# A change to a kernel

A Trainium2 kernel in Tile. Each change is traced through the code before it is run; then its result is given, and at the end why.

## The inputs

From the reference program:

~~~python
D_MODEL = 1024
BATCH = 1
SEQ = 1024
DEPTH = 1
DEC_BATCH = 8
DEC_SEQ = 1
PAST_LEN = 8192
PAGE_SIZE = 128
EXPAND = 2
D_MIX = EXPAND * D_MODEL
W_A = D_MIX // 2
W_B = D_MIX - W_A
CONV_WIDTH = 31
B_HEADS = 8
B_HEAD_DIM = W_B // B_HEADS
CHUNK = 128
D_IN = 3 * W_A + 3 * W_B
EPS = 1e-6
kernel_name = "hybrid_conv_chunkgmlp_decode_step"
_first_inputs = setup_inputs
_narrow_inputs = setup_inputs
~~~

The reference program's inputs, by name, type and shape:

~~~text
x_prompt: float32 [1, 1024, 1024]
x_sample: float32 [8, 1, 1024]
state_conv: float32 [1, 8, 30, 1024]
norm_g: float32 [1, 1024]
w_in: float32 [1, 1024, 6144]
conv_w: float32 [1, 31, 1024]
conv_b: float32 [1, 1024]
a_ln_g: float32 [1, 1024]
a_ln_b: float32 [1, 1024]
b_ln_g: float32 [1, 1024]
b_ln_b: float32 [1, 1024]
w_s: float32 [1, 8, 128, 128]
b_s: float32 [1, 8, 128]
w_out: float32 [1, 2048, 1024]
final_g: float32 [1024]
~~~

## The kernel

This version passes the check below.

~~~python
from collections import deque
from contextlib import ExitStack
import concourse.bass as bass
import concourse.tile as tile
from concourse import mybir
from concourse._compat import with_exitstack
from concourse.masks import make_identity
F32 = mybir.dt.float32
F32R = mybir.dt.float32r
AF = mybir.ActivationFunctionType
ALU = mybir.AluOpType
D = 1024
NP_ = 1024
NS = 8
NT = NP_ + NS
KT = 8
NG = 3
GW = NT // NG
WD = (128, 128, GW - 256)
CW = 31
H = CW - 1
EPS = 1e-6
WARM = 11
LAG = 2
PEWAIT = 2.5
UB = 4256
@with_exitstack
def body(ctx, tc, x_p, x_s, xT, w_in, w_out, state, stateT, conv_w, vecs, wsT, w00, b_s,
         yT, csT, cs_s, cv_p, cv_s):
    nc = tc.nc
    cpool = ctx.enter_context(tc.tile_pool(name="cpool", bufs=1))
    pool = ctx.enter_context(tc.tile_pool(name="pool", bufs=1))
    psp = ctx.enter_context(tc.tile_pool(name="psp", bufs=8, space=bass.MemoryType.PSUM))
    def U(shape, name, dt=F32):
        return pool.tile(shape, dt, tag="u", name=name, bufs=16)
    def BIG(shape, name, dt=F32):
        return pool.tile(shape, dt, tag="big", name=name, bufs=9)
    def HW(name):
        return pool.tile([128, KT, 2, GW], F32R, tag="hw", name=name, bufs=3)
    def MS(name):
        return psp.tile([128, 512], F32, tag="bank", name=name)
    def ZP(name):
        return [MS(f"{name}_{g}") for g in range(NG)]
    def C(shape, name, dt=F32):
        return cpool.tile(shape, dt, name=name)
    V = nc.vector
    A = nc.scalar
    T = nc.tensor
    G = nc.gpsimd
    ident = C([128, 128], "ident")
    make_identity(nc, ident)
    ones_m = C([128, 128], "ones_m")
    G.memset(ones_m, 1.0 / D)
    nhalf = C([128, 16], "nhalf")
    G.memset(nhalf, -0.5)
    vec = C([128, 7, 8], "vec")
    cw = C([128, 8, CW], "cw")
    w00t = C([8, 8], "w00t")
    dW = C([8, 8, 8], "dW")
    csmp = C([128, 8, 8], "csmp")
    small = C([128, 40], "small")
    st6 = C([128, 8, 4, 6], "st6")
    st6s = C([8, 2, 6], "st6s")
    mv = C([128, 9, 2], "mv")
    rs = C([128, 3, 9], "rs")
    CB, AG, AB, BG, BB, NGC, FG = range(7)
    est = {"pe": 0.0, "dve": 0.0}
    def dve(c):
        est["dve"] = max(est["dve"], est["pe"]) + c
    fill = deque()
    def pump(margin=1.0):
        while fill and est["dve"] < est["pe"] + margin:
            kind, cost, fn = fill[0]
            if kind == "pe" and margin < 1e8 and est["pe"] < est["dve"] + PEWAIT:
                return
            fill.popleft()
            fn()
            if kind == "pe":
                est["pe"] += cost
            else:
                dve(cost)
    steps = []
    a_k = [("gl", "val")]
    def pair(k):
        steps.extend([("gl", k), ("val", k)])
    def bpair(h):
        steps.extend([("bg", h), ("bu", h)])
    pair(0)
    for q in range(4):
        steps.extend([("v", 2 * q), ("v", 2 * q + 1)])
        pair(q + 1)
    bpair(0); pair(5); bpair(1); pair(6); bpair(2); pair(7)
    for h in range(3, 8):
        bpair(h)
    steps.extend(("ag", k) for k in range(8))
    N_IN = len(steps)
    steps.extend(("o", (g, half, nt)) for g in range(NG) for half in (1, 0) for nt in range(8))
    base = {"val": 0, "gl": 8, "ag": 16, "bu": 24, "v": 32, "bg": 40}
    NST = len(steps)
    wr, wh, wl = {}, {}, {}
    def load_w(s):
        if s < NST:
            kind, k = steps[s]
            wr[s] = U([128, KT * 128], f"wr{s}")
            src = w_out[k[1], k[2]] if kind == "o" else w_in[base[kind] + k]
            nc.sync.dma_start(wr[s], src.rearrange("p k n -> p (k n)"))
    def split_w(s):
        if s < NST:
            r = wr.pop(s)
            wh[s] = U([128, KT * 128], f"wh{s}", F32R)
            A.activation(wh[s], r, AF.Copy)
            wl[s] = U([128, KT * 128], f"wl{s}", F32R)
            V.tensor_tensor(out=wl[s], in0=r, in1=wh[s], op=ALU.subtract)
            dve(1.15)
    hx = [HW(f"hx{g}") for g in range(NG)]
    xt = {}
    def load_x(i):
        g, c = divmod(i, 3)
        n = WD[c]
        r = g * GW + 128 * c
        xt[i] = U([n, D], f"x{i}")
        if i < 8:
            nc.sync.dma_start(xt[i], x_p[r:r + n, :])
        else:
            nc.sync.dma_start(xt[i][:n - NS, :], x_p[r:, :])
            nc.sync.dma_start(xt[i][n - NS:, :], x_s)
    def rstd_x(i):
        n = WD[i % 3]
        junk = U([n, D], f"xj{i}") if i < 3 else xjunk[:n]
        A.activation(junk, xt[i], AF.Square, accum_out=small[:n, i:i + 1])
        V.tensor_scalar(out=small[:n, 10 + i:11 + i], in0=small[:n, i:i + 1], scalar1=1.0 / D,
                        scalar2=EPS, op0=ALU.mult, op1=ALU.add)
        G.tensor_tensor(out=small[:n, 20 + i:21 + i], in0=small[:n, 10 + i:11 + i],
                        in1=nhalf[:n, :1], op=ALU.pow)
        return small[:n, 20 + i:21 + i]
    xg = {}
    def load_xg(g, q):
        n = 3 if q < 2 else 2
        xg[g, q] = U([128, 3, GW], f"xg{g}_{q}")
        nc.sync.dma_start(xg[g, q][:, :n, :],
                          xT[384 * q:384 * q + 128 * n, g * GW:(g + 1) * GW].rearrange("(t p) s -> p t s", p=128))
    xr = {}
    def bcast_x(g):
        p = MS(f"xr{g}")
        for c, n in enumerate(WD):
            i = 3 * g + c
            T.matmul(p[:, 128 * c:128 * c + n], lhsT=small[:n, 20 + i:21 + i].to_broadcast([n, 128]),
                     rhs=ident[:n, :n], start=True, stop=True)
            xt.pop(i)
        xr[g] = p[:, :GW]
    def prep_x(g, q):
        n = 3 if q < 2 else 2
        t = xg.pop((g, q))
        for k in range(n):
            V.scalar_tensor_tensor(out=t[:, k, :], in0=t[:, k, :], scalar=vec[:, NGC, 3 * q + k:3 * q + k + 1],
                                   in1=xr[g], op0=ALU.mult, op1=ALU.mult)
        xg[g, q] = t
        A.activation(hx[g][:, 3 * q:3 * q + n, 0, :], t[:, :n, :], AF.Copy)
    def low_x(g, q):
        n = 3 if q < 2 else 2
        t = xg.pop((g, q))
        hv = hx[g][:, 3 * q:3 * q + n, 0, :]
        V.tensor_tensor(out=hx[g][:, 3 * q:3 * q + n, 1, :], in0=t[:, :n, :], in1=hv, op=ALU.subtract)
    zp = {}
    def mm(s, kts, groups, out=None):
        for kt in kts:
            cs = slice(kt * 128, kt * 128 + 128)
            for (w, e, first, last) in ((wh[s], 0, kt == 0, False), (wh[s], 1, False, False),
                                        (wl[s], 0, False, kt == KT - 1)):
                for g in groups:
                    T.matmul(zp[s][g][:, :GW], lhsT=w[:, cs], rhs=hx[g][:, kt, e, :],
                             start=first, stop=last)
                    est["pe"] += 0.1434
    def done_mm(s):
        wh.pop(s)
        wl.pop(s)
    sig, apad, cc, bg_t, t2, sgt = {}, {}, {}, {}, {}, {}
    vn = {}
    mixb = {}
    vs_ = {}
    Ssum = [None]
    def get_c(k):
        if k // 2 not in cc:
            cc[k // 2] = BIG([128, 2, NT], f"c{k // 2}")
        return cc[k // 2][:, k % 2, :]
    def conv_items(k):
        ap = apad[k]
        st = {}
        def start():
            c = get_c(k)
            st["c"] = c
            st["b"] = U([128, NP_], f"accb{k}")
            A.activation(c[:, :NP_], ap[:, 0:NP_], AF.Identity, scale=cw[:, k, 0:1],
                         bias=vec[:, CB, k:k + 1])
            A.activation(st["b"], ap[:, 1:1 + NP_], AF.Copy, scale=cw[:, k, 1:2])
            V.scalar_tensor_tensor(out=c[:, NP_:], in0=ap[:, H + NP_:H + NT], scalar=cw[:, k, H:CW],
                                   in1=csmp[:, k, :], op0=ALU.mult, op1=ALU.add)
        fill.append(("dve", 0.1, start))
        def tap(j):
            def f():
                o = st["c"][:, :NP_] if j % 2 == 0 else st["b"]
                V.scalar_tensor_tensor(out=o, in0=ap[:, j:j + NP_], scalar=cw[:, k, j:j + 1],
                                       in1=o, op0=ALU.mult, op1=ALU.add)
            return f
        for j in range(2, CW):
            fill.append(("dve", 1.2, tap(j)))
        def fin():
            c = st["c"]
            V.tensor_tensor(out=c[:, :NP_], in0=c[:, :NP_], in1=st["b"], op=ALU.add)
            apad.pop(k)
        fill.append(("dve", 1.15, fin))
        def acc():
            if k == 0:
                return
            if k == 1:
                Ssum[0] = U([128, NT], "ssum")
                V.tensor_tensor(out=Ssum[0], in0=get_c(0), in1=get_c(1), op=ALU.add)
            else:
                V.tensor_tensor(out=Ssum[0], in0=Ssum[0], in1=get_c(k), op=ALU.add)
        fill.append(("dve", 1.15 if k else 0.0, acc))
    ln = {}
    def ln_items():
        def mean():
            ln["m"] = U([128, NT], "lnmean")
            for g in range(NG):
                p = MS(f"lnm{g}")
                T.matmul(p[:, :GW], lhsT=ones_m, rhs=Ssum[0][:, g * GW:(g + 1) * GW], start=True, stop=True)
                A.activation(ln["m"][:, g * GW:(g + 1) * GW], p[:, :GW], AF.Copy)
            ln["q"] = U([128, NT], "lnq")
        fill.append(("pe", 1.8, mean))
        def cen(k):
            def f():
                c = get_c(k)
                V.tensor_tensor(out=c, in0=c, in1=ln["m"], op=ALU.subtract)
                if k == 0:
                    A.activation(ln["q"], c, AF.Square)
                else:
                    ln["s", k] = U([128, NT], f"lns{k}")
                    A.activation(ln["s", k], c, AF.Square)
            return f
        def qacc(k):
            def f():
                V.tensor_tensor(out=ln["q"], in0=ln["q"], in1=ln.pop(("s", k)), op=ALU.add)
            return f
        for k in range(8):
            fill.append(("dve", 1.15, cen(k)))
            if k >= 2:
                fill.append(("dve", 1.15, qacc(k - 1)))
        fill.append(("dve", 1.15, qacc(7)))
        def var():
            p = MS("lnv")
            for c in range(9):
                n = 128 if c < 8 else NS
                T.matmul(p[:n, c:c + 1], lhsT=ln["q"][:, 128 * c:128 * c + n], rhs=ones_m[:, :1],
                         start=True, stop=True)
            V.tensor_scalar(out=rs[:, 0, :8], in0=p[:, :8], scalar1=EPS, scalar2=None, op0=ALU.add)
            V.tensor_scalar(out=rs[:NS, 0, 8:9], in0=p[:NS, 8:9], scalar1=EPS, scalar2=None, op0=ALU.add)
            G.tensor_tensor(out=rs[:, 1, :8], in0=rs[:, 0, :8], in1=nhalf[:, :8], op=ALU.pow)
            G.tensor_tensor(out=rs[:NS, 1, 8:9], in0=rs[:NS, 0, 8:9], in1=nhalf[:NS, :1], op=ALU.pow)
            est["dve"] = max(est["dve"], est["pe"]) + 4.0
        fill.append(("pe", 2.0, var))
        def bc():
            ln["r"] = U([128, NT], "lnr")
            for q in range(3):
                p = MS(f"lnb{q}")
                w = 512 if q < 2 else NS
                for c in range(4 * q, min(4 * q + 4, 9)):
                    n = 128 if c < 8 else NS
                    o = 128 * (c - 4 * q)
                    T.matmul(p[:, o:o + n], lhsT=rs[:n, 1, c:c + 1].to_broadcast([n, 128]),
                             rhs=ident[:n, :n], start=True, stop=True)
                A.activation(ln["r"][:, 512 * q:512 * q + w], p[:, :w], AF.Copy)
            est["dve"] = max(est["dve"], est["pe"]) + 2.5
        fill.append(("pe", 2.0, bc))
        def nrm(k):
            def f():
                c = get_c(k)
                V.tensor_tensor(out=c, in0=c, in1=ln["r"], op=ALU.mult)
                A.activation(c, c, AF.Silu, scale=vec[:, AG, k:k + 1], bias=vec[:, AB, k:k + 1])
                ln["a", k] = True
            return f
        for k in range(8):
            fill.append(("dve", 1.15, nrm(k)))
    def v_transposes(k, vt):
        j, e = divmod(k, 2)
        if k == 0:
            vs_["t"] = U([NS, D], "vsm")
        vsm = vs_["t"]
        if e == 0:
            vn[j] = BIG([128, 8, 256], f"vn{j}")
        def part(q):
            def f():
                p = MS(f"vp{k}_{q}")
                if q < 2:
                    pv = p.rearrange("p (c d) -> p c d", c=4)
                    for c in range(4):
                        t0 = 128 * (4 * q + c)
                        T.transpose(pv[:, c, :], vt[:, t0:t0 + 128], ident)
                    A.activation(vn[j][:, 4 * q:4 * q + 4, 128 * e:128 * e + 128], pv, AF.Copy)
                else:
                    T.transpose(p[:NS, :128], vt[:, NP_:], ident)
                    A.activation(vsm[:, 128 * k:128 * k + 128], p[:NS, :128], AF.Copy)
                est["pe"] += 0.44
            return f
        return [part(0), part(1), part(2)]
    def v_stats(j):
        nc.sync.dma_start(cv_p[:, 256 * j:256 * j + 256], vn[j][:, 7, :])
        for c in range(8):
            V.bn_stats(st6[:, c, j, :], vn[j][:, c, :])
        dve(8 * 0.35)
    def v_aggr():
        nc.sync.dma_start(cv_s, vs_["t"])
        for c in range(8):
            V.bn_aggr(mv[:, c, :], st6[:, c, :, :])
        for q in range(2):
            V.bn_stats(st6s[:, q, :], vs_["t"][:, 512 * q:512 * q + 512])
        V.bn_aggr(mv[:NS, 8, :], st6s)
        dve(4.0)
        for (n, a, b) in ((128, 0, 8), (NS, 8, 9)):
            V.tensor_scalar(out=rs[:n, 0, a:b], in0=mv[:n, a:b, 1], scalar1=EPS, scalar2=None, op0=ALU.add)
            G.tensor_tensor(out=rs[:n, 1, a:b], in0=rs[:n, 0, a:b], in1=nhalf[:n, :b - a], op=ALU.pow)
        for (n, a, b) in ((128, 0, 8), (NS, 8, 9)):
            V.scalar_tensor_tensor(out=rs[:n, 2, a:b], in0=mv[:n, a:b, 0], scalar=-1.0, in1=rs[:n, 1, a:b],
                                   op0=ALU.mult, op1=ALU.mult)
    def v_norm(j, queue):
        def one(c):
            return lambda: A.activation(vn[j][:, c, :], vn[j][:, c, :], AF.Identity, scale=rs[:, 1, c:c + 1],
                                        bias=rs[:, 2, c:c + 1])
        queue.extend(one(c) for c in range(8))
        if j == 0:
            queue.append(lambda: A.activation(vs_["t"], vs_["t"], AF.Identity, scale=rs[:NS, 1, 8:9], bias=rs[:NS, 2, 8:9]))
    def gate_head(h):
        j, e = divmod(h, 2)
        t = U([128, NT], f"t2_{h}")
        t2[h] = t
        def part(q):
            def f():
                p = MS(f"gp{h}_{q}")
                if q < 2:
                    pv = p.rearrange("p (c d) -> p c d", c=4)
                    for c in range(4):
                        T.matmul(pv[:, c, :], lhsT=vn[j][:, 4 * q + c, 128 * e:128 * e + 128],
                                 rhs=wst[:, h, :], start=True, stop=True)
                    V.scalar_tensor_tensor(
                        out=t[:, 512 * q:512 * q + 512].rearrange("p (c d) -> p c d", c=4), in0=pv,
                        scalar=vec[:, BG, h:h + 1], in1=cg[:, h:h + 1, :].to_broadcast([128, 4, 128]),
                        op0=ALU.mult, op1=ALU.add)
                    dve(0.65)
                    est["pe"] += 0.87
                else:
                    T.matmul(p[:, :NS], lhsT=vs_["t"][:, 128 * h:128 * h + 128], rhs=dW[:, h, :],
                             start=True, stop=True)
                    V.scalar_tensor_tensor(
                        out=t[:, NP_:], in0=p[:, :NS], scalar=vec[:, BG, h:h + 1],
                        in1=cg[:, h, 0:1].to_broadcast([128, NS]), op0=ALU.mult, op1=ALU.add)
                    dve(0.15)
                    est["pe"] += 0.22
            return f
        return [part(0), part(1), part(2)]
    def evac(s):
        kind, k = steps[s]
        z = [b[:, :GW] for b in zp.pop(s)]
        def act(t, func):
            for g in range(NG):
                A.activation(t[:, g * GW:(g + 1) * GW], z[g], func)
        def mul(out, t):
            for g in range(NG):
                V.tensor_tensor(out=out[:, g * GW:(g + 1) * GW], in0=z[g], in1=t[:, g * GW:(g + 1) * GW], op=ALU.mult)
            dve(1.3)
        if kind == "gl":
            sig[k] = U([128, NT], f"sig{k}")
            act(sig[k], AF.Sigmoid)
            return []
        if kind == "val":
            ap = U([128, H + NT], f"apad{k}")
            apad[k] = ap
            V.memset(ap[:, :H], 0.0)
            mul(ap[:, H:], sig.pop(k))
            conv_items(k)
            if k == 7:
                ln_items()
            nc.sync.dma_start(csT[128 * k:128 * k + 128, :], ap[:, NP_:])
            return []
        if kind == "v":
            vt = U([128, NT], f"vt{k}")
            act(vt, AF.Copy)
            out = v_transposes(k, vt)
            if k % 2:
                out.append(lambda: v_stats(k // 2))
            if k == 7:
                out.append(v_aggr)
            return out
        if kind == "bg":
            bg_t[k] = U([128, NT], f"sgb{k}")
            act(bg_t[k], AF.Silu)
            return gate_head(k)
        if kind == "bu":
            g = bg_t.pop(k)
            mul(g, g)
            if k % 2 == 0:
                mixb[k // 2] = BIG([128, 2, NT], f"mb{k // 2}")
            V.tensor_tensor(out=mixb[k // 2][:, k % 2, :], in0=g, in1=t2.pop(k), op=ALU.mult)
            dve(1.15)
            return []
        if kind == "ag":
            sgt[k] = U([128, NT], f"sga{k}")
            act(sgt[k], AF.Silu)
            def fin():
                c = get_c(k)
                V.tensor_tensor(out=c, in0=c, in1=sgt.pop(k), op=ALU.mult)
            fill.append(("dve", 1.15, fin))
            return []
    m_ = {}
    yt = {}
    osq = {}
    po = {}
    def mixsrc(half, kt):
        return (mixb if half else cc)[kt // 2][:, kt % 2, :]
    def prep_m(g, half, kt):
        if kt == 0:
            m_[g, half] = HW(f"m{g}_{half}")
        m = m_[g, half]
        src = mixsrc(half, kt)[:, g * GW:(g + 1) * GW]
        A.activation(m[:, kt, 0, :], src, AF.Copy)
        V.tensor_tensor(out=m[:, kt, 1, :], in0=src, in1=m[:, kt, 0, :], op=ALU.subtract)
        dve(0.45)
    def mmo(s, kts):
        _, (g, half, nt) = steps[s]
        m = m_[g, half]
        z = po[g, nt]
        for kt in kts:
            cs = slice(kt * 128, kt * 128 + 128)
            for (w, e) in ((wh[s], 0), (wh[s], 1), (wl[s], 0)):
                T.matmul(z, lhsT=w[:, cs], rhs=m[:, kt, e, :], start=(half == 1 and kt == 0 and e == 0 and w is wh[s]),
                         stop=(half == 0 and kt == KT - 1 and w is wl[s]))
                est["pe"] += 0.1434
    def load_xr(g):
        for q in range(3):
            n = 3 if q < 2 else 2
            yt[g, q] = U([128, 3, GW], f"yt{g}_{q}")
            nc.sync.dma_start(yt[g, q][:, :n, :],
                              xT[384 * q:384 * q + 128 * n, g * GW:(g + 1) * GW].rearrange("(t p) s -> p t s", p=128))
    def evac_o(g, nt):
        y = yt[g, nt // 3][:, nt % 3, :]
        V.tensor_tensor(out=y, in0=po.pop((g, nt)), in1=y, op=ALU.add)
        if nt == 0:
            osq[g] = U([128, 3, GW], f"osq{g}")
        q = osq[g]
        A.activation(q[:, nt if nt < 2 else 2 - nt % 2, :], y, AF.Square)
        if 0 < nt < 7:
            V.tensor_tensor(out=q[:, 0, :], in0=q[:, 0, :], in1=q[:, 2 - nt % 2, :], op=ALU.add)
        dve(0.9)
    CH = ((0, 128), (128, 128), (256, GW - 256))
    def stat_o(g):
        p = MS(f"ov{g}")
        for c, (o, n) in enumerate(CH):
            for e in range(2):
                T.matmul(p[:n, c:c + 1], lhsT=osq[g][:, e, o:o + n], rhs=ones_m[:, :1], start=e == 0, stop=e == 1)
        V.tensor_scalar(out=rs[:, 0, 0:2], in0=p[:, 0:2], scalar1=EPS, scalar2=None, op0=ALU.add)
        V.tensor_scalar(out=rs[:CH[2][1], 0, 2:3], in0=p[:CH[2][1], 2:3], scalar1=EPS, scalar2=None, op0=ALU.add)
        G.tensor_tensor(out=rs[:, 1, 0:3], in0=rs[:, 0, 0:3], in1=nhalf[:, :3], op=ALU.pow)
    def bcast_o(g):
        p = MS(f"ob{g}")
        for c, (o, n) in enumerate(CH):
            T.matmul(p[:, o:o + n], lhsT=rs[:n, 1, c:c + 1].to_broadcast([n, 128]), rhs=ident[:n, :n],
                     start=True, stop=True)
        po[g, "r"] = p[:, :GW]
    def norm_o(g, nts):
        for nt in nts:
            y = yt[g, nt // 3][:, nt % 3, :]
            V.scalar_tensor_tensor(out=y, in0=y, scalar=vec[:, FG, nt:nt + 1], in1=po[g, "r"], op0=ALU.mult,
                                   op1=ALU.mult)
            def put(nt=nt, y=y):
                nc.sync.dma_start(yT[128 * nt:128 * nt + 128, g * GW:(g + 1) * GW], y)
            if g < 2:
                outq.append(put)
            else:
                put()
            dve(0.5)
    outq = deque()
    with tc.manual_schedule():
        load_x(0)
        load_x(1)
        load_x(2)
        load_w(0)
        nc.sync.dma_start(vec, vecs)
        load_x(3)
        load_x(4)
        load_x(5)
        load_w(1)
        load_xg(1, 0)
        load_xg(1, 1)
        load_xg(1, 2)
        warm = MS("warm")
        for _ in range(WARM):
            T.matmul(warm[:, :128], lhsT=ones_m, rhs=ident, start=True, stop=True)
        xjunk = U([128, D], "xjunk")
        dg = U([128, 3, 128], "dg")
        for i in range(3):
            r = rstd_x(i)
            n = WD[i]
            V.tensor_scalar(out=dg[:n, i, :n], in0=ident[:n, :n], scalar1=r, scalar2=None, op0=ALU.mult)
        split_w(0)
        def t0(kt):
            p = MS(f"xd{kt}")
            for i in range(3):
                n = WD[i]
                T.matmul(p[:, 128 * i:128 * i + n], lhsT=xt[i][:, 128 * kt:128 * kt + 128], rhs=dg[:n, i, :n],
                         start=True, stop=True)
            est["pe"] += 0.65
            A.activation(hx[0][:, kt, 0, :], p[:, :GW], AF.Copy, scale=vec[:, NGC, kt:kt + 1])
            V.scalar_tensor_tensor(out=hx[0][:, kt, 1, :], in0=p[:, :GW], scalar=vec[:, NGC, kt:kt + 1],
                                   in1=hx[0][:, kt, 0, :], op0=ALU.mult, op1=ALU.subtract)
        zp[0] = ZP("zp0")
        extra = {2: [lambda: rstd_x(3)], 3: [lambda: rstd_x(4)], 4: [lambda: rstd_x(5)], 5: [lambda: split_w(1)]}
        for kt in range(8):
            t0(kt)
            if kt >= LAG:
                mm(0, [kt - LAG], [0])
            for f in extra.get(kt, ()):
                f()
        for i in range(6, 9):
            load_x(i)
        for q in range(3):
            load_xg(2, q)
        load_w(2)
        nc.sync.dma_start(cw, conv_w)
        bcast_x(1)
        mm(0, range(8 - LAG, 8), [0])
        prep_x(1, 0)
        zp[1] = ZP("zp1")
        prep_x(1, 1)
        rstd_x(6)
        low_x(1, 0)
        mm(1, range(0, 8), [0])
        prep_x(1, 2)
        rstd_x(7)
        low_x(1, 1)
        mm(0, range(0, 3), [1])
        rstd_x(8)
        low_x(1, 2)
        mm(0, range(3, 6), [1])
        bcast_x(2)
        mm(0, range(6, 8), [1])
        prep_x(2, 0)
        prep_x(2, 1)
        low_x(2, 0)
        mm(1, range(0, 8), [1])
        prep_x(2, 2)
        low_x(2, 1)
        low_x(2, 2)
        mm(0, range(0, 8), [2])
        load_w(3)
        split_w(2)
        evac(0)
        done_mm(0)
        wst = U([128, 8, 128], "wst")
        nc.sync.dma_start(wst, wsT)
        nc.sync.dma_start(w00t, w00.to_broadcast([8, 8]))
        bsb = U([128, 8, 128], "bsb")
        nc.sync.dma_start(bsb, b_s.to_broadcast([128, 8, 128]))
        stt = BIG([128, 8, 8, H], "stt")
        nc.sync.dma_start(stt, stateT)
        mm(1, range(0, 8), [2])
        G.affine_select(out=wst, in_=wst, pattern=[[0, 8], [1, 128]], compare_op=ALU.is_ge, fill=0.0,
                        base=0, channel_multiplier=-1)
        V.tensor_tensor(out=stt, in0=stt, in1=cw[:, :, None, :H].to_broadcast([128, 8, 8, H]), op=ALU.mult)
        V.tensor_reduce(out=csmp, in_=stt, axis=mybir.AxisListType.X, op=ALU.add)
        V.tensor_tensor(out=csmp, in0=csmp, in1=vec[:, CB, :, None].to_broadcast([128, 8, 8]), op=ALU.add)
        V.tensor_tensor(out=dW, in0=ident[:8, None, :8].to_broadcast([8, 8, 8]),
                        in1=w00t[:, :, None].to_broadcast([8, 8, 8]), op=ALU.mult)
        dve(5.0)
        nc.sync.dma_start(cs_s, state[:, 1:, :])
        cg = U([128, 8, 128], "cg")
        def make_c():
            for q in range(2):
                p = MS(f"rsum{q}")
                T.matmul(p, lhsT=ones_m, rhs=wst[:, 4 * q:4 * q + 4, :], start=True, stop=True)
                est["pe"] += 0.86
                for e in range(4):
                    h = 4 * q + e
                    V.tensor_scalar(out=cg[:, h, :], in0=p[:, 128 * e:128 * e + 128],
                                    scalar1=vec[:, BB, h:h + 1], scalar2=float(D), op0=ALU.mult, op1=ALU.mult)
            V.tensor_tensor(out=cg, in0=cg, in1=bsb, op=ALU.add)
            dve(3.0)
        afill = deque()
        for s in range(2, N_IN):
            zp[s] = ZP(f"zp{s}")
            last = s == N_IN - 1
            if not last:
                mm(s, [0], range(NG))
            else:
                mm(s, range(0, 4), [0])
            work = list(evac(s - 1))
            done_mm(s - 1)
            if s == 2:
                work.append(make_c)
            load_w(s + 2)
            split_w(s + 1)
            if last:
                load_w(s + 3)
                split_w(s + 2)
            pump()
            if last:
                mm(s, range(4, 8), [0])
                for kt in range(8):
                    prep_m(0, 1, kt)
                for g in (1, 2):
                    mm(s, range(0, 4), [g])
                    pump()
                    mm(s, range(4, 8), [g])
                    pump()
                continue
            mm(s, [1], range(NG))
            pump()
            mm(s, [2], range(NG))
            pump()
            for i, kt in enumerate(range(3, 8)):
                if i < len(work):
                    work[i]()
                for _ in range(2):
                    if afill:
                        afill.popleft()()
                pump()
                mm(s, [kt], range(NG))
                pump()
            if steps[s] == ("gl", 4):
                for j in range(4):
                    v_norm(j, afill)
        evac(N_IN - 1)
        done_mm(N_IN - 1)
        for kt in range(8):
            fill.append(("dve", 0.0, lambda kt=kt: prep_m(0, 0, kt)))
        pend = None
        for s in range(N_IN, NST):
            _, (g, half, nt) = steps[s]
            if half == 1:
                po[g, nt] = MS(f"po{g}_{nt}")[:, :GW]
            mmo(s, range(0, 2))
            if s > N_IN:
                done_mm(s - 1)
            if pend:
                evac_o(*pend)
                pend = None
            load_w(s + 3)
            split_w(s + 2)
            if half == 0 and nt == 0:
                load_xr(g)
            for _ in range(2):
                if outq:
                    outq.popleft()()
            if half == 0 and nt == 0:
                m_.pop((g, 1))
            mmo(s, range(2, 5))
            pump(8.0)
            if half == 1:
                if g > 0 and nt == 1:
                    stat_o(g - 1)
                if g > 0 and nt == 2:
                    bcast_o(g - 1)
                if g > 0 and 3 <= nt < 7:
                    norm_o(g - 1, (2 * nt - 6, 2 * nt - 5))
                if g > 0:
                    prep_m(g, 0, nt)
                elif nt == 7:
                    pump(1e9)
            elif g < 2:
                prep_m(g + 1, 1, nt)
            mmo(s, range(5, 8))
            pump(8.0)
            if half == 0:
                pend = (g, nt)
        evac_o(*pend)
        stat_o(2)
        bcast_o(2)
        norm_o(2, range(8))
_INS = ["x_p", "x_s", "xT", "w_in", "w_out", "state", "stateT", "conv_w", "vecs", "wsT", "w00", "b_s"]
_OUTS = [("yT", (1024, 1032)), ("csT", (1024, 38)), ("cs_s", (8, 29, 1024)), ("cv_p", (128, 1024)),
         ("cv_s", (8, 1024))]
def kernel(x_prompt, x_sample, state_conv, norm_g, w_in, conv_w, conv_b, a_ln_g, a_ln_b, b_ln_g, b_ln_b,
           w_s, b_s, w_out, final_g):
    import numpy as np
    import concourse.bacc as bacc
    from concourse.bass_utils import run_bass_kernel_spmd
    def col(v):
        return np.asarray(v).reshape(8, 128).T
    xp = np.asarray(x_prompt)[0]
    xs = np.asarray(x_sample)[:, 0, :]
    st = np.asarray(state_conv)[0]
    ws = np.asarray(w_s)[0]
    arr = {
        "x_p": xp,
        "x_s": xs,
        "xT": np.concatenate([xp, xs], axis=0).T,
        "w_in": np.asarray(w_in)[0].reshape(8, 128, 48, 128).transpose(2, 1, 0, 3),
        "w_out": np.asarray(w_out)[0].reshape(2, 8, 128, 8, 128).transpose(0, 3, 2, 1, 4),
        "state": st,
        "stateT": st.transpose(2, 0, 1).reshape(8, 128, 8, 30).transpose(1, 0, 2, 3),
        "conv_w": np.asarray(conv_w)[0].T.reshape(8, 128, 31).transpose(1, 0, 2),
        "vecs": np.stack([col(v) for v in (conv_b, a_ln_g, a_ln_b, b_ln_g, b_ln_b, norm_g, final_g)], axis=1),
        "wsT": ws.transpose(2, 0, 1),
        "w00": ws[:, 0, 0].reshape(1, 8),
        "b_s": np.asarray(b_s).reshape(1, 8, 128),
    }
    arr = {k: np.ascontiguousarray(v) for k, v in arr.items()}
    nc = bacc.Bacc("TRN2", target_bir_lowering=False, num_devices=1)
    args = [nc.dram_tensor(n, arr[n].shape, mybir.dt.from_np(arr[n].dtype), kind="ExternalInput").ap() for n in _INS]
    args += [nc.dram_tensor(n, s, F32, kind="ExternalOutput").ap() for n, s in _OUTS]
    with tile.TileContext(nc) as tc:
        body(tc, *args)
    r = run_bass_kernel_spmd(nc, [arr], core_ids=[0]).results[0]
    y = np.ascontiguousarray(r["yT"].T)
    cs = np.ascontiguousarray(r["csT"].T)
    return (y[:1024].reshape(1, 1024, 1024), y[1024:].reshape(8, 1, 1024),
            cs[:30].reshape(1, 1, 30, 1024), np.concatenate([r["cs_s"], cs[30:, None]], axis=1)[None],
            r["cv_p"].reshape(1, 1, 128, 1024), r["cv_s"].reshape(1, 8, 1, 1024))
~~~

## The check

Each version is built for the chip and then run in the instruction-level simulator with its race detector on. The run must end, and the outputs must be finite and agree with the reference within bounds. A version can fail by a data race, a semaphore race, a deadlock, NaN or inf, wrong values, a read of memory that it has not written, or a refusal by the build. The simulator fills memory that was never written with NaN and refuses most reads of bytes that still belong to an earlier tile. Tile gives a tile its slot at its first write; tiles of one tag take their slots in the order in which the code first writes them, while other ready work may be reordered; a deadlock over slots is found when the kernel is built.

## Change 1, to the kernel above

~~~diff
--- before.py
+++ after.py
@@ -128,8 +128,8 @@
         n = WD[i % 3]
         junk = U([n, D], f"xj{i}") if i < 3 else xjunk[:n]
         A.activation(junk, xt[i], AF.Square, accum_out=small[:n, i:i + 1])
-        V.tensor_scalar(out=small[:n, 10 + i:11 + i], in0=small[:n, i:i + 1], scalar1=1.0 / D,
-                        scalar2=EPS, op0=ALU.mult, op1=ALU.add)
+        (V if i < 6 else G).tensor_scalar(out=small[:n, 10 + i:11 + i], in0=small[:n, i:i + 1], scalar1=1.0 / D,
+                                          scalar2=EPS, op0=ALU.mult, op1=ALU.add)
         G.tensor_tensor(out=small[:n, 20 + i:21 + i], in0=small[:n, 10 + i:11 + i],
                         in1=nhalf[:n, :1], op=ALU.pow)
         return small[:n, 20 + i:21 + i]
@@ -488,9 +488,9 @@
         load_x(4)
         load_x(5)
         load_w(1)
-        load_xg(1, 0)
-        load_xg(1, 1)
-        load_xg(1, 2)
+        for q in range(3):
+            load_xg(1, q)
+            load_x(6 + q)
         warm = MS("warm")
         for _ in range(WARM):
             T.matmul(warm[:, :128], lhsT=ones_m, rhs=ident, start=True, stop=True)
@@ -519,25 +519,23 @@
                 mm(0, [kt - LAG], [0])
             for f in extra.get(kt, ()):
                 f()
-        for i in range(6, 9):
-            load_x(i)
         for q in range(3):
             load_xg(2, q)
         load_w(2)
         nc.sync.dma_start(cw, conv_w)
         bcast_x(1)
         mm(0, range(8 - LAG, 8), [0])
+        rstd_x(6)
         prep_x(1, 0)
         zp[1] = ZP("zp1")
+        rstd_x(7)
         prep_x(1, 1)
-        rstd_x(6)
         low_x(1, 0)
         mm(1, range(0, 8), [0])
+        rstd_x(8)
         prep_x(1, 2)
-        rstd_x(7)
         low_x(1, 1)
         mm(0, range(0, 3), [1])
-        rstd_x(8)
         low_x(1, 2)
         mm(0, range(3, 6), [1])
         bcast_x(2)
~~~

### Trace

1. Hunks in order.
   - `rstd_x`: the mean/EPS step moves from V to G for i ≥ 6. It touches `small[:n, 10+i]` and reads `small[:n, i]`.
   - Prologue: `load_x(6)`, `load_x(7)` and `load_x(8)` now follow `load_xg(1, 0)`, `(1, 1)` and `(1, 2)`. All are tiles of tag "u", `bufs=16`.
   - After the t0 loop: the three `load_x` calls are gone, and `rstd_x(6)`, `rstd_x(7)` and `rstd_x(8)` move a few calls earlier. They write `xjunk` and columns 6..8, 16..18 and 26..28 of `small`.

2. The G `tensor_scalar`. Its operands are SBUF [n,1] fp32 with immediate scalars, and no PSUM is touched, which respects the Trainium skill's PSUM page (GpSimd cannot reach PSUM). The input is the `accum_out` of the activation on A, and Tile tracks that dependency across engines. The next G `pow` reads what this step writes, and Tile tracks that dependency too. This closes.

3. The moved `rstd_x` calls. Is anything read before it is written? `bcast_x(2)` reads `small[:n, 26..28]` and still comes after `rstd_x(8)`. `xt[6..8]` are set in the prologue and popped in `bcast_x(2)`. `xjunk` is first written by `rstd_x(3)` in the trip kt=2. Names and data close.

4. Do the earlier loads fit in the 16 slots of "u"? Count first writes in code order.
   - x0, x1, x2: 3. wr0: 4. x3, x4, x5: 7. wr1: 8.
   - xg1_0: 9. x6: 10. xg1_1: 11. x7: 12. xg1_2: 13. x8: 14.
   - `warm` is a PSUM tile. `xjunk = U(...)` takes no slot yet.
   - `rstd_x(0)` writes xj0: 15. Then `dg[:n, 0, :n]` is written: 16.
   - xj0 has no reader after its activation, so xj1 takes its slot, and xj2 follows xj1. After the three trips, 15 are live: the 14 plus dg.

5. `split_w(0)`. `A.activation(wh[s], r, AF.Copy)` takes slot 16. Then `V.tensor_tensor(out=wl[s], in0=r, in1=wh[s], ...)` first writes wl0, the 17th tile. wr0 and wh0 are inputs of that same instruction, so neither can be free before it.

6. Can another of the 16 be released first?
   - x3, x4, x5: their read is the Square in `rstd_x(3..5)`, at kt=2..4. It writes `xjunk`, a "u" tile whose first write follows wl0 in tag order. Not available.
   - x6, x7, x8: read by Squares into the same `xjunk`, later still.
   - wr1: read by `split_w(1)` at kt=5, whose outputs wh1 and wl1 are later "u" tiles.
   - xg1_*: last read by `low_x(1, q)`, which needs `xr[1]` from `bcast_x(1)`, after x3..x5's statistics. Those need `xjunk`.
   - x0, x1, x2 and dg: last read by the matmuls of `t0(7)`.

7. Can `t0(7)` run before wl0? On V, the hx low write in each `t0`, `V.scalar_tensor_tensor(out=hx[0][:, kt, 1, :], ...)`, stands behind the wl0 write. On PE, the trip kt=2 runs `mm(0, [0], [0])`, whose third matmul has `lhsT=wl[0]`, and `t0(3)` to `t0(7)` stand behind it. The code is inside `with tc.manual_schedule():`, whose name says that the written order is kept. In that order wl0 waits for the slot of x0..x2 or dg, these wait for `t0(7)`, `t0(7)` waits for `mm(0, [0], [0])`, and that waits for wl0. The cycle is closed.

8. Would reordering open it? If PE and V could hoist all of t0 past wl0, dg and x0..x2 would free. Nothing in t0 reads wl0. The implementation of `manual_schedule` is not printed, so this is the one residual way out.

9. Cross-check with the version before the change. The same place holds 11 + dg + wh0 + wl0 = 14. wr0 then leaves (13) and xjunk enters (14). x3..x5 leave by kt=4 (11), and `split_w(1)` brings 13. It fits with 3 to spare at kt=5 and with 2 at wl0. The change adds exactly 3 early tiles, one more than the 2 spare slots at wl0.

10. Remaining places. `load_xg(2, q)` and `load_w(2)` come after t0(7), when slots would be plentiful. PSUM tiles and their order are unchanged. No bytes are added, since `bufs` stays 16. No value changes beyond the engine of one affine step.

11. Weighing. The engine move and the earlier statistics are sound. The prologue hoist makes 17 simultaneous "u" tiles at the first write of wl0, and every holder's last use is that write itself or stands behind it. A slot deadlock found at build is the forecast. Only free reordering under the manual schedule would avoid it.

Verdict before the run: it deadlocks (chance of passing: 7 in 100).

### Result

The version deadlocked.

~~~text
DeadlockException: Deadlock detected!
Tile wl0_149 (needed by I-150, InstTensorTensor from kernel.py::113) is waiting for a slot of tag 'u' of pool 'pool' (bufs=16); all of that tag's slots are held by dg_131, wh0_147, wr0_94, wr1_103, x0_88, x1_90, x2_92, x3_97, x4_99, x5_101, x6_107, x7_111, x8_115, xg1_0_105, xg1_1_109, xg1_2_113.
If the tiles on a line above must be live at the same time, raise bufs= for their tag or give some of them another tag.
  line 707, in kernel: with tile.TileContext(nc) as tc:
~~~

## Trying a fix

Steps 4 to 6 found this fault: `wl0_149` is the 17th tile of tag `u` with `bufs=16`, refused by I-150. The early `x6_107`, `x7_111` and `x8_115` are three tiles where two slots were spare, so one load must move behind `xjunk`.

~~~diff
--- before.py
+++ after.py
@@ -491,5 +491,6 @@
         for q in range(3):
             load_xg(1, q)
-            load_x(6 + q)
+            if q < 2:
+                load_x(6 + q)
         warm = MS("warm")
         for _ in range(WARM):
@@ -513,5 +514,5 @@
                                    in1=hx[0][:, kt, 0, :], op0=ALU.mult, op1=ALU.subtract)
         zp[0] = ZP("zp0")
-        extra = {2: [lambda: rstd_x(3)], 3: [lambda: rstd_x(4)], 4: [lambda: rstd_x(5)], 5: [lambda: split_w(1)]}
+        extra = {2: [lambda: rstd_x(3), lambda: load_x(8)], 3: [lambda: rstd_x(4)], 4: [lambda: rstd_x(5)], 5: [lambda: split_w(1)]}
         for kt in range(8):
             t0(kt)
~~~

With x6 and x7 early, wl0 is the 16th tile. wr0 then leaves and `xjunk` makes 16 again; x3 leaves after its Square and x8 takes a slot. Once x4 and x5 leave, 14 remain, so wh1 and wl1 reach 16 before wr1 leaves. After `t0(7)`, room returns. The risk is the zero spare at these places, and a later fault in the moved `tensor_scalar`, which the deadlock may have hidden. The counts close, so a pass is expected. Chance of passing: 88 in 100.

The patched version passed the check.

The run confirms that 16 slots suffice; the patched version was not run on a chip. The patch cures the fault for the check. It gives up only the prologue place of `load_x(8)`. "one load must move behind `xjunk`" is too strong: the message also offers another tag, and by count the load that moves could be `load_xg(1, 2)` instead (not run). No run tested either hunk alone.

## Why change 1 failed

A tile holds its slot from its first write until its last use. A first write that finds every slot of its tag held closes a cycle when each holder's last use is in the writing instruction itself, as for `wr0`, or stands behind it. The rule comes from the stated check and the build's refusal. Before the change, `load_x(i)` for 6 to 8 stood after the t0 loop, so these tiles took no slot until `wl0` and `wl1` had theirs.

On a chip. The build stops while the instructions are being ordered, so no program exists and nothing reaches a chip.

The trace in hindsight. The forecast of the deadlock was right. Steps 4 to 7 decided it, and step 9 gave the margin that the repair then used: two spare slots against three added tiles. "Plentiful" in step 10 is loose: after `t0(7)` eleven `u` tiles would be live, which leaves five slots for the four tiles of `load_xg(2, q)` and `load_w(2)`. Step 8 left open whether hoisting t0 past wl0 could break the cycle, since `manual_schedule` is not printed; the result settles that it did not. Step 7 leaned on the name of that scheduler for its ordering. The failure itself did not test the engine move in step 2; the patched version keeps that move and the earlier `rstd_x` calls, and passed.

To carry over. When loads are hoisted into a prologue and share a tag with compute tiles, count the live tiles at each later first write of that tag, and ask for each holder whether its last use is the waiting instruction itself or stands behind it.
